# A change to a kernel

A Trainium2 kernel in raw Bass. Each change is traced through the code before it is run; then its result is given, and at the end why.

## The inputs

From the reference program:

~~~python
D_MODEL = 2048
BATCH = 1
SEQ = 256
DEPTH = 1
GMLP_CHUNK = 128
GMLP_GROUPS = 4
GMLP_GROUP_DIM = 128
GMLP_WIDTH = GMLP_GROUPS * GMLP_GROUP_DIM
DN_HEADS = 8
DN_HEAD_DIM = 128
DN_WIDTH = DN_HEADS * DN_HEAD_DIM
DN_CONV = 4
DN_CHUNK = 64
XA_HEADS = 4
XA_HEAD_DIM = 128
XA_WIDTH = XA_HEADS * XA_HEAD_DIM
N_MEM = 256
MIX_WIDTH = GMLP_WIDTH + DN_WIDTH + XA_WIDTH
EPS = 1e-6
SEG_WIDTHS = (GMLP_WIDTH, GMLP_WIDTH, GMLP_WIDTH,
              DN_WIDTH, DN_WIDTH, DN_WIDTH, DN_WIDTH, DN_HEADS, DN_HEADS,
              XA_WIDTH, XA_WIDTH)
IN_WIDTH = sum(SEG_WIDTHS)
SPLIT_POINTS = tuple(sum(SEG_WIDTHS[:i + 1]) for i in range(len(SEG_WIDTHS) - 1))
CHUNK = 64
Q_BLOCK = 2 * CHUNK
HEAD_DIM = 128
SB_HEADS = 8
FOX_HEADS = 8
SB_WIDTH = SB_HEADS * HEAD_DIM
FOX_WIDTH = FOX_HEADS * HEAD_DIM
IN_SPLITS = [SB_WIDTH, SB_WIDTH, SB_WIDTH,
             FOX_WIDTH, FOX_WIDTH, FOX_WIDTH,
             FOX_HEADS,
             D_MODEL, D_MODEL]
PEER_HEADS = 8
def setup_inputs(seed=0):
    out = dict(first_inputs(seed))
    for name, value in second_inputs(seed + 1).items():
        if name != "x":
            out[name + "_2"] = value
    return out
def setup_inputs(seed=0):
    import zlib
    import numpy as np
    out = dict(_drawn_inputs(seed))
    spreads = {}
    factors = {'mem_norm_g': 4.917,
     'norm_mix_gain_2': 2.681,
     'norm_final_gain_2': 7.358,
     'norm_ffn_gain_2': 4.768}
    for name, (base, spread) in spreads.items():
        noise = np.random.default_rng([zlib.crc32(name.encode()), seed]).standard_normal(out[name].shape)
        drawn = base * np.exp(spread * noise) if base else spread * noise
        out[name] = __import__('jax').numpy.asarray(drawn.astype(out[name].dtype))
    for name, factor in factors.items():
        out[name] = (out[name] * factor).astype(out[name].dtype)
    return out
~~~

## The kernel

This version passes the check below. Parts that the changes do not touch are left out, as marked.

~~~python
import concourse.bass as bass
from concourse import mybir
from concourse.alu_op_type import AluOpType as ALU
from contextlib import ExitStack
F32 = mybir.dt.float32
F32R = mybir.dt.float32r
U32 = mybir.dt.uint32
ACT = mybir.ActivationFunctionType
AX = mybir.AxisListType.X
P = 128
D = 2048
KT = D // P
S = 256
TT = S // P
# ... lines 15 to 23 left out
LEVELS = 6
TAPS = 4
TOPK = 16
# ... lines 27 to 33 stand in the diff
U_KV = 0
U_IN = U_KV + KV_UNITS
U_OUT = U_IN + IN_UNITS
# ... lines 37 to 39 left out
U_Q = U_OUT2 + OUT_UNITS
U_EXP = U_Q + OUT_UNITS
U_END = U_EXP + EXPERT_CHUNKS * CHUNK_UNITS
# ... lines 43 to 49 stand in the diff
    import numpy as np
    a, b = np.arange(P)[:, None], np.arange(P)[None, :]
    same = (a // CHUNK) == (b // CHUNK)
# ... lines 53 to 63 left out
def first_unit(kind, e):
    return U_EXP + KT * ORDER.index((kind, e))
# ... lines 66 to 80 left out
def program(nc, ap, out, g_dram):
    ctx = ExitStack()
    with ctx:
        base = [16512]
        def at(name, shape, off, dt=F32):
            return nc.alloc_sbuf_tensor_at(name, shape, dt, offset=off)
        def take(nbytes):
            off = base[0]
            base[0] += (nbytes + 31) // 32 * 32
            assert base[0] <= 229344, base[0]
            return off
        def sem(name):
# ... lines 93 to 100 stand in the diff
        xhi = at("xhi", [P, KT, S], o_hi, F32R)
        xlo = at("xlo", [P, KT, S], o_lo, F32R)
        take(64)
        o_whi = take(16 * K)
        whi = at("whi", [P, 4, HALF, P], o_whi, F32R)
        wlo = at("wlo", [P, 4, HALF, P], take(16 * K), F32R)
        cst = at("cst", [P, NCONST, P], take(NCONST * 512))
        gains = at("gains", [P, 6, KT], take(6 * KT * 4))
# ... lines 109 to 112 left out
        rstd = at("rstd", [P, S], take(S * 4))
        o_A = base[0]
        assert all((o - o_whi) % 1024 == 1024 - 64 for o in (o_T, o_hi, o_lo, o_A))
        A = lambda k: o_A + int(k * K)
        def c(n):
            return cst[:, n, :]
        ab_bias, a_log, f_bias, eps = small[:, 16:32], small[:, 32:40], small[:, 40:48], small[:, 9:10]
        ident = c(IDENT)
# ... lines 121 to 144 left out
        red = at("red", [P, S], A(64.5))
# ... lines 146 to 169 left out
        sm = A(64.5)
# ... lines 171 to 198 left out
        fcol = at("fcol", [P, TT, 8], sm + 192)
        f8 = at("f8", [8, S], sm + 128 + K)
        ft8 = at("ft8", [8, S], sm + 128 + K)
        cf8 = at("cf8", [8, S], sm + 128 + 2 * K)
        skt = at("skt", [P, 16, P], A(48))
# ... lines 204 to 212 stand in the diff
        tl = at("tl", [P, 8, TOPK], A(60.5), U32)
# ... lines 214 to 220 stand in the diff
        gst = at("gst", [P, 2, P, 16], A(32))
        offs = (o_T, A(0), A(16))
        hidden = [at(f"hidden{n}", [P, KT, S], o) for n, o in enumerate(offs)]
# ... lines 224 to 240 stand in the diff
        hi_ready, lo_ready, pe_half = sem("hi_ready"), sem("lo_ready"), sem("pe_half")
        evac = [sem("evac0"), sem("evac1")]
        v_chain, a_chain = sem("v_chain"), sem("a_chain")
        cst_in, x_ld, tab_ld, out_st = (sem(n) for n in ("cst_in", "x_ld", "tab_ld", "out_st"))
        mem_ld = [sem(f"mem_ld{q}") for q in range(4)]
        norm_sq, norm_red, norm_sum, norm_std = (sem(n) for n in ("norm_sq", "norm_red", "norm_sum", "norm_std"))
# ... lines 247 to 249 left out
        def sg(name):
            if name not in signals:
                signals[name] = sem(name)
            return signals[name]
        def gated(e):
            up = hid_upper if e < EXPERT_CHUNKS - 2 else (xhi, xlo)[e % 2]
            return up, hid_lower[e % 3]
        GH = HEADS // 2
# ... lines 258 to 261 left out
        val = (banks[:, 6:8, :].rearrange("p b n -> p (b n)"), banks[:, 0:2, :].rearrange("p b n -> p (b n)"))
        scan_o, scan_ds, scan_ss = banks[:, 2, :], banks[:, 3:5, :].rearrange("p b n -> p (b n)"), banks[:, 5, :]
        def pq(g):
            two = banks[:, 6:8, :] if g % 2 == 0 else banks[:, 0:2, :]
            return two[:, 0, :], two[:, 1, :]
# ... lines 267 to 273 stand in the diff
                lead = i * 8 + (2 * (u0 + j) - 6)
                if not (isinstance(lead, int) and lead <= 0):
                    sp.wait_ge(lo_ready, lead)
                n = i * RING + j
                sp.dma_start(raw[:, j, :, :].rearrange("p k m -> p (k m)"),
# ... lines 279 to 284 left out
            sp.dma_start(cst[:], ap["consts"]).then_inc(cst_in, 16)
            load(ap["w_kv"], U_KV, 0, 1)
            sp.dma_start(X[:], ap["x"]).then_inc(x_ld, 16)
            sp.dma_start(cw[:], ap["conv"]).then_inc(cst_in, 16)
            sp.dma_start(wab[:], ap["w_abf"]).then_inc(cst_in, 16)
            sp.dma_start(small[:, 0:1], ap["dn_g"]).then_inc(cst_in, 16)
            sp.dma_start(small[:, 1:9], ap["gmlp_ln"]).then_inc(cst_in, 16)
            sp.dma_start(small[:, 16:48], ap["head_rows"]).then_inc(cst_in, 16)
# ... lines 293 to 298 left out
            sp.wait_ge(sg("xa_out"), 1)
            sp.dma_start(wst[:], ap["ws"]).then_inc(tab_ld, 16)
            sp.dma_start(bs_row[:], ap["bs"]).then_inc(tab_ld, 16)
# ... lines 302 to 306 left out
            stream(ap["w_br"], BR_UNITS, U_BR)
            stream(ap["w_out2"], OUT_UNITS, U_OUT2)
            sp.wait_ge(sg("merged"), KT // 2)
# ... lines 310 to 320 stand in the diff
                with pool.Fori(u0 // RING, u1 // RING) as i:
                    for j in range(RING):
                        for h in range(2):
                            s = (2 * j + h) % 4
                            pool.wait_ge(hi_ready, i * 8 + (2 * j + h + 1))
                            pool.tensor_tensor(wlo[:, s, :, :], raw[:, j, h * HALF:(h + 1) * HALF, :],
                                               whi[:, s, :, :].bitcast(F32), ALU.subtract).then_inc(lo_ready, 1)
# ... lines 328 to 333 left out
        def _(act):
            step = Chain(act, a_chain)
            def conv_unit(i, u0, d):
                j = d % RING
                act.wait_ge(raw_in[j], i * 16 + 16 * ((u0 + d) // RING + 1))
                for h in range(2):
                    lead = i * 8 + (2 * (u0 + d) + h - 3)
                    if not (isinstance(i, int) and lead <= 0):
                        act.wait_ge(pe_half, lead)
                    act.activation(whi[:, (2 * j + h) % 4, :, :], raw[:, j, h * HALF:(h + 1) * HALF, :],
                                   ACT.Copy).then_inc(hi_ready, 1)
            def segment(u0, n, body=None, first=False, after=None):
                def run(i):
                    for j in range(RING):
                        if u0 + j + 1 < U_END or not isinstance(i, int):
                            conv_unit(i, u0, j + 1)
                        if body:
                            body(i, j, u0)
                        if after and j in after:
                            after[j]()
                if after is not None:
                    assert n == RING
                    return run(0)
                if first:
                    run(0)
                with act.Fori(1 if first else 0, n // RING) as i:
                    run(i)
            def into(dst, func):
                def body(i, j, u0):
                    act.wait_ge(pe_half, i * 8 + (2 * (u0 + j) + 2))
                    act.activation(dst[:, bass.ds(i * RING + j, 1), :], unit_ps[:, j % 2:j % 2 + 1, 0:S], func
                                   ).then_inc(evac[j % 2], 1)
                return body
            def wait_units(u):
                act.wait_ge(evac[0], u // 2)
                act.wait_ge(evac[1], u // 2)
            def norm_squares(n, src, ready, dst=T16):
# ... lines 371 to 376 stand in the diff
                    act.wait_ge(evac[u % 2], (u0 + u) // 2 + 1)
                    act.activation(bhi[:, u, :], X[:, u, :], ACT.Copy, scale=gain(u)).then_inc(sg("res_hi"), 1)
                    if second is not None:
                        act.activation(sq2[:, u, :], X[:, u, :], ACT.Square, scale=second(u))
                    act.activation(T16[:, u, :], X[:, u, :], ACT.Square).then_inc(sg("res_sq"), 1)
            def rsqrt_of(dst, sums, n):
                step(act.activation(dst, sums, ACT.Ln, scale=1.0 / n, bias=eps))
                return act.activation(dst, dst, ACT.Exp, scale=-0.5)
            def norm_root(n, dst=rstd):
                act.wait_ge(norm_sum, n + 1)
                rsqrt_of(dst[:], psf[:, 0:S], D).then_inc(norm_std, 1)
            def upper_quarter(q, ready, src=T16, dst=xhi):
                act.wait_ge(*ready)
                act.activation(dst[:, 4 * q:4 * q + 4, :], src[:, 4 * q:4 * q + 4, :], ACT.Copy).then_inc(lin_hi, 1)
            def upper(ready, src=T16, dst=xhi):
# ... lines 392 to 422 left out
            for n in range(8):
                act.activation(xa_p[:, n, :], psf[:, 1024 + n * S:1024 + (n + 1) * S], ACT.Exp, bias=nx[:, n:n + 1],
                               accum_out=rs[:, n:n + 1]).then_inc(sg("xa_exp"), 1)
# ... lines 426 to 535 left out
            for g in range(2):
                act.wait_ge(sg("fx_max"), g + 1)
                for n in range(2 * GH):
                    src = za_g[g][:, n * P:(n + 1) * P] if n < GH else za_g[g][:, GH * P + (n - GH) * S:GH * P + (n - GH + 1) * S]
                    col = slice(2 * GH * g + n, 2 * GH * g + n + 1)
                    act.activation(src, src, ACT.Exp, bias=nfx[:, col], accum_out=rfx[:, col]).then_inc(sg("fx_exp"), 1)
            for g in range(2):
                act.wait_ge(sg("fx_pt_mm"), g + 1)
                act.activation(zb_g[g], at_banks[g][:, 0:SCORES], ACT.Copy).then_inc(sg("fx_pt"), 1)
# ... lines 545 to 554 left out
            def gather(g16):
                b = g16 % 2
                if g16 >= 2:
                    act.wait_ge(sg(f"gate_store{b}"), g16 // 2 * 16)
                    act.wait_ge(sg("gated_first"), g16 - 1)
                for q in range(4):
                    act.wait_ge(sg("gate_mm"), g16 * 16 + (4 * q + 4))
                    act.activation(gst[:, b, :, 4 * q:4 * q + 4].rearrange("p e t -> p t e"),
                                   ps[:, q, :].rearrange("p (t e) -> p t e", t=4), ACT.Copy).then_inc(sg("gate_out"), 1)
# ... lines 564 to 569 stand in the diff
                else:
                    act.wait_ge(sg("gated_first"), S // ONEHOTS)
                    for b in range(2):
# ... lines 573 to 611 stand in the diff
                    load_gates(EXPERT_CHUNKS - 2)
                    quarter(3, {})
                elif kind == "up":
# ... lines 615 to 618 left out
                    segment(u0 + 4, 12)
                elif e == EXPERT_CHUNKS - 3:
# ... lines 621 to 642 stand in the diff
            def gain_col(gain, k):
                return gains[:, gain, k:k + 1]
            def scale_tiles(ks, src, gain, by, dst, done):
                for k in ks:
                    ins = dve.scalar_tensor_tensor(dst[:, k, :], src[:, k, :], gain(k), by[:], ALU.mult, ALU.mult)
                    if done is not None and k % 4 == 3:
                        ins.then_inc(done, 1)
            def lower_quarter(n, q, src=T16, hi=xhi, lo=xlo):
                dve.wait_ge(lin_hi, 4 * n + q + 1)
                dve.tensor_tensor(lo[:, 4 * q:4 * q + 4, :], src[:, 4 * q:4 * q + 4, :],
                                  hi[:, 4 * q:4 * q + 4, :].bitcast(F32), ALU.subtract).then_inc((lin_lo, lin_lo2)[q // 2], 1)
# ... lines 654 to 656 left out
            def residual_tiles(n, u0, gain, two=False):
                for u in range(OUT_UNITS):
                    dve.wait_ge(pe_half, 2 * (u0 + u) + 2)
                    dve.tensor_tensor(X[:, u, :], unit_ps[:, u % 2, 0:S], X[:, u, :], ALU.add).then_inc(evac[u % 2], 1)
# ... lines 661 to 677 left out
            def segment(u0, n, body):
                with dve.Fori(0, n // RING) as i:
                    for j in range(RING):
                        dve.wait_ge(pe_half, i * 8 + (2 * (u0 + j) + 2))
                        body(i, j).then_inc(evac[j % 2], 1)
# ... lines 683 to 691 left out
            def tile_sum(dst, src, done=None):
                ins = dve.tensor_reduce(dst, src.rearrange("p k n -> p n k"), AX, ALU.add)
                step(ins) if done is None else ins.then_inc(done, 1)
# ... lines 695 to 698 left out
            def add_to_x(i, j):
                return dve.tensor_tensor(blk(X, i, j), unit_ps[:, j % 2:j % 2 + 1, 0:S], blk(X, i, j), ALU.add)
# ... lines 701 to 874 left out
            dve.scalar_tensor_tensor(rstd[:], psf[:, 512:512 + S], 1.0 / D, rstd[:], ALU.mult, ALU.add).then_inc(sg("mean_sq"), 1)
# ... lines 876 to 950 left out
            with dve.Fori(0, BR_UNITS // 2) as i:
                ga = sga[:, bass.ds(i * 2, 2), :].rearrange("p a n -> p (a n)")
                gb = sgb[:, bass.ds(i * 2, 2), :].rearrange("p a n -> p (a n)")
                dve.wait_ge(pe_half, i * 4 + (2 * U_BR + 2))
                dve.tensor_tensor(ga, unit_ps[:, 0, :], ga, ALU.mult).then_inc(evac[0], 1)
                dve.wait_ge(pe_half, i * 4 + (2 * U_BR + 4))
                dve.tensor_tensor(gb, unit_ps[:, 1, :], gb, ALU.mult).then_inc(evac[1], 1)
                dve.wait_ge(evac[1], i + (U_BR // 2 + 1))
                dve.tensor_tensor(ga, ga, gb, ALU.add).then_inc(sg("merged"), 1)
            lower(L_MERGED, sga)
            residual_tiles(1, U_OUT2, lambda k: gain_col(G_FFN, k))
            dve.wait_ge(norm_std, N_X3 + 1)
# ... lines 963 to 968 left out
            def top16(vals, idx, src):
                work = rest[:, 0:src.shape[-1]]
                step(dve.max(vals[:, 0:8], src))
                step(dve.max_index(idx[:, 0:8], vals[:, 0:8], src))
# ... lines 973 to 1006 stand in the diff
                    ins.then_inc(sg("gate_arg"), 1)
                else:
                    step(ins)
            dve.wait_ge(sg("gate_exp"), 1)
            for t in range(TT):
# ... lines 1012 to 1014 left out
                dve.tensor_tensor(g3, g3, gs[:].unsqueeze(2).broadcast_to([P, 8, TOPK]), ALU.mult).then_inc(sg("picked"), 1)
# ... lines 1016 to 1021 left out
            def onehots(g16):
                for b8 in range(0, ONEHOTS, 8):
# ... lines 1024 to 1038 stand in the diff
            onehots(0)
            for g16 in range(1, S // ONEHOTS):
                onehots(g16)
                gate_first(g16 - 1)
            gate_first(S // ONEHOTS - 1)
            def gate_quarter(e, q):
                upper, lower_ = gated(e)
                if q == 0 and e == 0:
# ... lines 1047 to 1054 stand in the diff
                    elif e:
                        dve.wait_ge(pe_half, 2 * (first_unit("down", e - 1) + KT))
                ks = slice(4 * q, 4 * q + 4)
                h = hidden[e % 3][:, ks, :]
                h4 = h.rearrange("p a (g n) -> p a g n", g=16)
# ... lines 1060 to 1095 stand in the diff
                return nc.tensor.matmul(o, lhsT, rhs, start=start, stop=stop, **k)
            beats = [0]
            def pause(k, z):
# ... lines 1099 to 1103 left out
            def unit_body(u, j, hi, lo, par, paired=False, fresh=None, between=None, paused=False):
                s0 = (2 * j) % 4
                o = unit_ps[:, j % 2, :]
                if not (isinstance(par, int) and par == 0):
                    pe.wait_ge(evac[j % 2], par)
                for h in range(2):
                    def tile(k):
                        return k + HALF * (j % 2) if paired else k + HALF * h
                    def upper_x(k):
                        if fresh is not None and k % 4 == 0:
                            pe.wait_ge(*fresh(tile(k) // 4)[0])
                    def lower_x(k):
                        if fresh is not None and k % 4 == 0:
                            pe.wait_ge(*fresh(tile(k) // 4)[1])
# ... lines 1118 to 1132 left out
                    def with_lower_w(stop):
                        pe.wait_ge(lo_ready, u * 2 + (2 * j + h + 1))
# ... lines 1135 to 1143 left out
                    z.then_inc(pe_half, 1)
                    if between is not None and h == 0:
                        between()
            def split(n):
                return lambda q: ((lin_hi, 4 * n + q + 1), ((lin_lo, lin_lo2)[q // 2], 2 * n + q % 2 + 1))
            def tiles(n):
                return lambda q: ((sg("res_hi"), KT * n + 4 * q + 4), (sg("res_lo"), KT * n + 4 * q + 4))
            def gates_of(e):
# ... lines 1152 to 1199 stand in the diff
                    z = mm(psf[:, 0:S], ones, halves[:, h, :], h == 0, h == 1)
                z.then_inc(norm_sum, 1)
            def tile_sums(reds, squares, two=False):
                pe.wait_ge(norm_red, reds)
                mm(psf[:, 0:S], ones, red[:], True, False)
                if two:
                    mm(psf[:, 512:512 + S], ones, red_sq2, True, False)
                for k in range(12, KT):
                    pe.wait_ge(*squares(k))
                    z = mm(psf[:, 0:S], ones, T16[:, k, :], False, k == KT - 1)
                    if two:
                        z = mm(psf[:, 512:512 + S], ones, sq2[:, k, :], False, k == KT - 1)
                z.then_inc(norm_sum, 1)
            def by_tile(n):
                return lambda k: (sg("res_sq"), KT * n + k + 1)
            def tr(o, i, idn=None):
                return nc.tensor.transpose(o, i, ident if idn is None else idn)
# ... lines 1217 to 1378 left out
            last = lambda h: h % 4 == 3
# ... lines 1380 to 1435 left out
            def wait_units(u):
                pe.wait_ge(evac[0], u // 2)
                pe.wait_ge(evac[1], u // 2)
# ... lines 1439 to 1500 left out
                weighted_values(g, sg("wv_mm"))
            segment(U_BR, BR_UNITS, paired=True, fresh=split(L_ATT))
            segment(U_OUT2, OUT_UNITS, fresh=split(L_MERGED))
# ... lines 1504 to 1515 stand in the diff
                for t in range(TT):
                    for a in range(3):
                        z = tr(psf[:, 2048 + (4 * t + a) * P:2048 + (4 * t + a + 1) * P], picks[:, t, a, :])
                z.then_inc(sg("picks_t"), 1)
            def gates(g16):
                for q in range(4):
                    if g16:
                        pe.wait_ge(sg("gate_out"), g16 * 4 + (q - 3))
                    if q % 2 == 0:
                        pe.wait_ge(sg("oh2"), g16 * 2 + (q // 2 + 1))
                    for b in range(4 * q, 4 * q + 4):
                        pe.wait_ge(sg("oh"), g16 * 16 + (b + 1))
# ... lines 1528 to 1553 stand in the diff
    from concourse.bass_utils import run_bass_kernel_spmd
    def units(w):
        k, n = w.shape
        return w.reshape(k // P, P, n // P, P).transpose(2, 1, 0, 3).reshape(n // P, P, k)
# ... lines 1558 to 1566 left out
    w2 = x["w_in_2"][0]
    cuts2 = np.cumsum([0] + [1024] * 6 + [8, 2048, 2048])
    qa, ka, va, qb, kb, vb, fl, ga, gb = (w2[:, cuts2[i]:cuts2[i + 1]] for i in range(9))
# ... lines 1570 to 1584 stand in the diff
        "dn_g": x["dn_norm_g"][0].reshape(P, 1),
        "gmlp_ln": np.concatenate([column(x["gmlp_ln_g"][0]), column(x["gmlp_ln_b"][0])], 1),
        "ws": x["gmlp_ws"][0].transpose(2, 0, 1),
        "bs": x["gmlp_bs"][0].reshape(1, GROUPS * P),
# ... lines 1589 to 1596 left out
        "w_exp": np.concatenate([(up if kind == "up" else down)[e] for kind, e in ORDER]),
    }
# ... lines 1599 to 1607 stand in the diff
~~~

## The check

Each version is built for the chip and then run in the instruction-level simulator with its race detector on. The run must end, and the outputs must be finite and agree with the reference within bounds. A version can fail by a data race, a semaphore race, a deadlock, NaN or inf, wrong values, a read of memory that it has not written, or a refusal by the build. The simulator fills memory that was never written with NaN and refuses most reads of bytes that still belong to an earlier tile.

## Change 1, to the kernel above

~~~diff
--- before.py
+++ after.py
@@ -27,7 +27,9 @@
 RING = 4
 HALF = KT // 2
 ONEHOTS = 16
-GATE_GROUPS = (0,) + (1, 1, 1, 2) * 3 + (1, 0, 0)
+PAIRS = TOPK + 7 * 8 + 8
+GATE_START = 7
+GATE_GROUPS = (0,) * GATE_START + (1, 1, 0) * 8 + (0,)
 KV_UNITS, IN_UNITS, OUT_UNITS, IN2_UNITS, BR_UNITS = 8, 52, KT, 80, KT // 2 * 2
 EXPERT_CHUNKS = 8
 CHUNK_UNITS = 2 * KT
@@ -43,7 +45,7 @@
 AHEAD = 3
 IDENT, ONES, TRI_LE, TRI_LT, TRI_GT, C64_LE, C64_GT, IOTA, LEVEL0 = range(9)
 NCONST = LEVEL0 + LEVELS
-G_MEM, G_LN, G_FINAL, G_MIX, G_FFN = range(5)
+G_MEM, G_LN, G_FINAL, G_MIX, G_FFN, G_OUT = range(6)
 N_MEM, N_X, N_X1, N_X3, N_OUT = range(5)
 L_MEM, L_X, L_MIXED, L_IN2, L_ATT, L_MERGED, L_EXP = range(7)
 def shape_constants():
@@ -93,8 +95,7 @@
             return ctx.enter_context(nc.semaphore(name))
         K = 1024
         raw = at("raw", [P, RING, KT, P], take(32 * K))
-        o_X = take(16 * K)
-        X = at("X", [P, KT, S], o_X)
+        X = at("X", [P, KT, S], take(16 * K))
         o_T = take(16 * K)
         T16 = at("T16", [P, KT, S], o_T)
         o_hi, o_lo = take(16 * K), take(16 * K)
@@ -204,9 +205,11 @@
         picks = at("picks", [P, TT, 3, P], A(24))
         sc = at("sc", [P, TT, 16, P], A(32))
         cand = at("cand", [P, 8, S], A(48))
+        pairs = at("pairs", [P, 8, PAIRS], A(48))
+        over = at("over", [P, 8, TOPK], A(62.125))
+        tail = at("tail", [P, 8, TOPK], A(62.625))
         v16 = at("v16", [P, 16, TOPK], A(56))
         i16 = at("i16", [P, 16, TOPK], A(57), U32)
-        if16 = at("if16", [P, 16, TOPK], A(58))
         ts = at("ts", [P, 8, TOPK], A(59))
         ti = at("ti", [P, 8, TOPK], A(59.5), U32)
         th = at("th", [P, 8, TOPK], A(60), U32)
@@ -214,7 +217,7 @@
         thf = at("thf", [P, 8, TOPK], A(61))
         tlf = at("tlf", [P, 8, TOPK], A(61.5))
         gs = at("gs", [P, 8], A(62))
-        rest = at("rest", [P, 2 * P], A(63))
+        rest = at("rest", [P, P], A(63.25))
         sel = at("sel", [P, 3, S], A(64.25))
         oh1 = at("oh1", [P, ONEHOTS, P], A(48))
         oh2 = at("oh2", [P, ONEHOTS, P], A(56))
@@ -224,17 +227,13 @@
         hid_lower = [at(f"hid_lower{n}", [P, KT, S], o, F32R) for n, o in enumerate(offs)]
         hid_upper = at("hid_upper", [P, KT, S], A(48), F32R)
         gch = at("gch", [P, 16, KT, 16], A(32))
-        Xt = at("Xt", [P, 4, TT, 4 * P], o_X)
-        gain_row = at("gain_row", [P, 4, 4 * P], A(16))
-        sq_out = at("sq_out", [P, 4, TT, 4 * P], o_T)
-        Xg = at("Xg", [P, 4, TT, 4 * P], A(32))
-        ssq = at("ssq", [P, TT, 4], sm)
-        rfin = at("rfin", [P, TT], sm + 32)
         banks = ctx.enter_context(nc.psum_tensor("banks", [P, 8, 512], F32))
         unit_ps = banks[:, 0:2, :]
         ps = banks[:, 2:8, :]
         psf = ps.rearrange("p b n -> p (b n)")
-        down_ps = lambda G, t: banks[:, 2 + 2 * (G % 2) + t, :]
+        iota_ps = banks[:, 7, 3 * P:4 * P]
+        first_ps = banks[:, 7, 2 * P:3 * P]
+        index_ps = banks[:, 7, 0:2 * P]
         ps_a = banks[:, 4:8, :].rearrange("p b n -> p (b n)")
         ps_b = banks[:, 0:4, :].rearrange("p b n -> p (b n)")
         raw_in = [sem(f"raw_in{r}") for r in range(RING)]
@@ -267,7 +266,7 @@
         block = ctx.enter_context(nc.Block())
         @block.sync
         def _(sp):
-            sp.dma_start(gains[:, 0:5, :], ap["gains"]).then_inc(sg("gains_in"), 16)
+            sp.dma_start(gains[:], ap["gains"]).then_inc(sg("gains_in"), 16)
             for q in range(4):
                 sp.dma_start(mem_in[:, 4 * q:4 * q + 4, :], ap["mem"][:, 4 * q:4 * q + 4, :]).then_inc(mem_ld[q], 16)
             def load(src, u0, i, j):
@@ -310,11 +309,6 @@
             sp.dma_start(skt[:], ap["sub_keys"]).then_inc(tab_ld, 16)
             stream(ap["w_q"], OUT_UNITS, U_Q)
             stream(ap["w_exp"], EXPERT_CHUNKS * CHUNK_UNITS, U_EXP)
-            rows_of = out.rearrange("(t p) (q n) -> q p t n", p=P, n=4 * P)
-            for q, sem_, n in ((0, sg("fin_act"), TT), (2, sg("fin_dve"), TT), (1, sg("fin_act"), 2 * TT), (3, sg("fin_dve"), 2 * TT)):
-                sp.wait_ge(sem_, n)
-                sp.dma_start(rows_of[q], Xg[:, q, :, :]).then_inc(out_st, 16)
-            sp.wait_ge(out_st, 4 * 16)
         @block.gpsimd
         def _(pool):
             def lower(u0, u1):
@@ -371,6 +365,21 @@
                 for q in range(4):
                     act.wait_ge(*ready[q])
                     act.activation(dst[:, 4 * q:4 * q + 4, :], src[:, 4 * q:4 * q + 4, :], ACT.Square).then_inc(norm_sq, 1)
+            def residual_segment(n, u0):
+                def squares(k0, n):
+                    act.activation(T16[:, k0:k0 + n, :], X[:, k0:k0 + n, :], ACT.Square).then_inc(norm_sq, 1)
+                segment(u0, 8)
+                wait_units(u0 + 4)
+                squares(0, 4)
+                segment(u0 + 8, 4)
+                wait_units(u0 + 8)
+                squares(4, 4)
+                segment(u0 + 12, 4, after={})
+                wait_units(u0 + 12)
+                squares(8, 4)
+                for k in range(12, KT):
+                    act.wait_ge(evac[k % 2], (u0 + k) // 2 + 1)
+                    squares(k, 1)
             def residual_tiles(u0, gain, second=None):
                 for u in range(OUT_UNITS):
                     conv_unit(0, u0, u + 1)
@@ -564,6 +573,11 @@
                 act.wait_ge(sg("gate_out"), g16 * 4 + 4)
                 act.dma_start(g_dram[g16],
                               gst[:, b, :, :].rearrange("p e t -> p (e t)")).then_inc(sg(f"gate_store{b}"), 16)
+            def upper_halves():
+                act.wait_ge(sg("gated_first"), S // ONEHOTS)
+                act.wait_ge(sg("gate_mm"), S)
+                for q in range(4):
+                    act.activation(hid_upper[:, 4 * q:4 * q + 4, :], hidden[0][:, 4 * q:4 * q + 4, :], ACT.Copy).then_inc(sg("hid_hi"), 1)
             def load_gates(e):
                 if e > 1:
                     act.wait_ge(sg("gates_used"), 4 * (e - 1))
@@ -573,39 +587,30 @@
                         act.wait_ge(sg(f"gate_store{b}"), 8 * 16)
                 act.dma_start(gch[:], g_dram[:, :, e * (KT * 16):(e + 1) * (KT * 16)].rearrange("g p n -> p g n")
                               ).then_inc(sg("gate_in"), 16)
+            scf = sc[:].rearrange("p t a n -> p (t a n)")
+            for n in range(8):
+                act.wait_ge(sg("key_scores"), n + 1)
+                act.activation(scf[:, n * 512:(n + 1) * 512], ps[:, n % 5, :], ACT.Copy).then_inc(sg("key_out"), 1)
             def exp_gates():
                 act.wait_ge(sg("gate_arg"), 1)
                 g3 = picks[:, :, 2, :]
                 act.activation(g3, g3, ACT.Exp).then_inc(sg("gate_exp"), 1)
-            def token_rows(q):
-                act.wait_ge(sg("xt_mm"), q + 1)
-                for t in range(TT):
-                    act.activation(Xt[:, q, t, :], down_ps(q, t), ACT.Copy).then_inc(sg("xt_out"), 1)
-            def load_gain():
-                act.wait_ge(pe_half, 2 * (first_unit("down", EXPERT_CHUNKS - 3) + KT))
-                act.dma_start(gain_row[:], ap["gain_row"]).then_inc(sg("gain_row"), 16)
-            def squares(q):
-                act.wait_ge(sg("down_out"), TT * (4 * (EXPERT_CHUNKS - 1) + q + 1))
-                for t in range(TT):
-                    act.activation(sq_out[:, q, t, :], Xt[:, q, t, :], ACT.Square, accum_out=ssq[:, t, q:q + 1]).then_inc(sg("ssq"), 1)
             for kind, e in ORDER:
                 u0 = first_unit(kind, e)
                 gelu = into(hidden[e % 3], ACT.Gelu_apprx_tanh) if kind == "up" else None
                 quarter = lambda q, after: segment(u0 + 4 * q, 4, gelu and into_at(hidden[e % 3], 4 * q), after=after)
                 into_at = lambda dst, k0: into(dst[:, k0:k0 + 4, :], ACT.Gelu_apprx_tanh)
-                if (kind, e) == ("up", 1):
-                    quarter(0, {2: lambda: token_rows(0), 3: lambda: token_rows(1)})
-                    quarter(1, {})
-                    quarter(2, {2: lambda: token_rows(2), 3: lambda: token_rows(3)})
-                    quarter(3, {3: exp_gates})
-                elif (kind, e) == ("up", 2):
-                    done = 0
+                if (kind, e) in (("up", 1), ("up", 2)):
                     for q in range(4):
                         after = {}
                         for j in range(4):
-                            n = GATE_GROUPS[4 * q + j]
-                            after[j] = lambda g0=done, n=n: [gather(g) for g in range(g0, g0 + n)]
-                            done += n
+                            n = KT * (e - 1) + 4 * q + j
+                            if n == GATE_START - 1:
+                                after[j] = exp_gates
+                            elif GATE_GROUPS[n]:
+                                after[j] = lambda g=sum(GATE_GROUPS[:n]): gather(g)
+                            elif n == 2 * KT - 1:
+                                after[j] = upper_halves
                         quarter(q, after)
                 elif (kind, e) == ("up", EXPERT_CHUNKS - 1):
                     segment(u0, 12, gelu)
@@ -621,22 +626,14 @@
                     segment(u0, 12)
                     quarter(3, {0: lambda: load_gates(EXPERT_CHUNKS - 1)})
                 elif e == EXPERT_CHUNKS - 2:
-                    segment(u0, 4)
-                    quarter(1, {1: load_gain})
-                    segment(u0 + 8, 8)
+                    segment(u0, KT)
                 else:
-                    quarter(0, {})
-                    for q in range(1, 4):
-                        quarter(q, {})
-                        squares(q - 1)
-                    squares(3)
-            act.wait_ge(sg("mean_sq"), 2)
-            rsqrt_of(rfin[:], rfin[:], D).then_inc(norm_std, 1)
-            act.wait_ge(norm_std, N_OUT + 1)
-            act.wait_ge(sg("xg"), 6)
-            for q in range(2):
-                for t in range(TT):
-                    act.activation(Xg[:, q, t, :], Xg[:, q, t, :], ACT.Copy, scale=rfin[:, t:t + 1]).then_inc(sg("fin_act"), 1)
+                    residual_segment(N_OUT, u0)
+            norm_root(N_OUT)
+            for q in range(4):
+                act.wait_ge(sg("result"), q + 1)
+                act.dma_start(out[:, 4 * q:4 * q + 4, :], T16[:, 4 * q:4 * q + 4, :]).then_inc(out_st, 16)
+            act.wait_ge(out_st, 4 * 16)
         @block.vector
         def _(dve):
             step = Chain(dve, v_chain)
@@ -973,34 +970,42 @@
                 step(dve.match_replace(work, vals[:, 0:8], src, -3.0e38))
                 step(dve.max(vals[:, 8:16], work))
                 step(dve.max_index(idx[:, 8:16], vals[:, 8:16], work))
-            scf = sc[:].rearrange("p t a n -> p (t a n)")
-            for n in range(8):
-                dve.wait_ge(sg("key_scores"), n + 1)
-                dve.tensor_copy(scf[:, n * 512:(n + 1) * 512], ps[:, n % 6, :]).then_inc(sg("key_out"), 1)
-            dve.wait_ge(sg("key_out"), 8)
             heads = lambda t: t.rearrange("p (h k) -> p h k", h=8)
             for t in range(TT):
                 for hp in range(16):
+                    if hp % 4 == 0:
+                        dve.wait_ge(sg("key_out"), 4 * t + hp // 4 + 1)
                     top16(v16[:, hp, :], i16[:, hp, :], sc[:, t, hp, :])
-                step(dve.tensor_copy(if16[:], i16[:]))
+                if t == 0:
+                    dve.wait_ge(sg("iota"), 1)
                 v4_ = v16[:].rearrange("p (h two) k -> p h two k", two=2)
-                i4_ = if16[:].rearrange("p (h two) k -> p h two k", two=2)
+                step(dve.tensor_copy(index_ps, i16[:].rearrange("p a k -> p (a k)")))
+                i4_ = index_ps.rearrange("p (h two k) -> p h two k", two=2, k=TOPK)
+                first, second = first_ps.rearrange("p (h k) -> p h k", h=8), v4_[:, :, 1, :]
+                step(dve.tensor_copy(first, v4_[:, :, 0, :]))
+                dve.tensor_tensor(pairs[:, :, 0:TOPK], first[:, :, 0:1].broadcast_to([P, 8, TOPK]), second, ALU.add)
+                dve.tensor_tensor(pairs[:, :, TOPK:PAIRS - 8].rearrange("p h (i j) -> p h i j", j=8),
+                                  first[:, :, 1:8].unsqueeze(3).broadcast_to([P, 8, 7, 8]),
+                                  second[:, :, 0:8].unsqueeze(2).broadcast_to([P, 8, 7, 8]), ALU.add)
+                step(dve.tensor_tensor(pairs[:, :, PAIRS - 8:PAIRS], first[:, :, 8:TOPK], second[:, :, 0:1].broadcast_to([P, 8, 8]), ALU.add))
                 for h in range(8):
-                    step(dve.tensor_tensor(cand[:, h, :].rearrange("p (i j) -> p i j", i=TOPK),
-                                           v4_[:, h, 0, :].unsqueeze(2).broadcast_to([P, TOPK, TOPK]),
-                                           v4_[:, h, 1, :].unsqueeze(1).broadcast_to([P, TOPK, TOPK]), ALU.add))
-                for h in range(8):
-                    top16(ts[:, h, :], ti[:, h, :], cand[:, h, :])
-                step(dve.tensor_scalar(th[:], ti[:], 4, None, ALU.logical_shift_right))
-                step(dve.tensor_scalar(tl[:], ti[:], 15, None, ALU.bitwise_and))
+                    top16(ts[:, h, :], ti[:, h, :], pairs[:, h, :])
+                step(dve.tensor_scalar(th[:], ti[:], 3, None, ALU.logical_shift_right))
+                step(dve.tensor_scalar(tl[:], ti[:], 7, None, ALU.bitwise_and))
                 step(dve.tensor_copy(thf[:], th[:]))
                 step(dve.tensor_copy(tlf[:], tl[:]))
-                iota16 = cst[:, IOTA, 0:TOPK].unsqueeze(1).broadcast_to([P, P, TOPK])
+                step(dve.scalar_tensor_tensor(over[:], thf[:], float(PAIRS // 8 - 1), tlf[:], ALU.is_equal, ALU.mult))
+                step(dve.tensor_scalar(tail[:], thf[:], 1.0, 8.0, ALU.is_equal, ALU.mult))
+                step(dve.tensor_scalar(thf[:], thf[:], -1.0, 0.0, ALU.add, ALU.max))
+                step(dve.tensor_tensor(tlf[:], tlf[:], over[:], ALU.subtract))
+                step(dve.tensor_tensor(thf[:], thf[:], over[:], ALU.add))
+                step(dve.tensor_tensor(tlf[:], tlf[:], tail[:], ALU.add))
+                iota16 = iota_ps[:, 0:TOPK].unsqueeze(1).broadcast_to([P, P, TOPK])
                 c3 = cand[:].rearrange("p h (k j) -> p (h k) j", j=TOPK)
                 c4 = cand[:].rearrange("p h (k j) -> p h k j", j=TOPK)
                 for half, pos in enumerate((thf, tlf)):
                     step(dve.tensor_tensor(c3, iota16, pos[:].rearrange("p h k -> p (h k)").unsqueeze(2).broadcast_to([P, P, TOPK]), ALU.is_equal))
-                    step(dve.tensor_tensor(c4, c4, i4_[:, :, half, :].unsqueeze(2).broadcast_to([P, 8, TOPK, TOPK]), ALU.mult))
+                    step(dve.tensor_tensor(c4, i4_[:, :, half, :].unsqueeze(2).broadcast_to([P, 8, TOPK, TOPK]), c4, ALU.mult))
                     step(dve.tensor_reduce(picks[:, t, half, :], c3, AX, ALU.add))
                 ins = dve.tensor_tensor(heads(picks[:, t, 2, :]), ts[:], ts[:, :, 0:1].broadcast_to([P, 8, TOPK]), ALU.subtract)
                 if t == TT - 1:
@@ -1024,15 +1029,16 @@
                     if g16:
                         dve.wait_ge(sg("gate_mm"), g16 * ONEHOTS + (b8 + 8 - ONEHOTS))
                     row = sel[:, 1, g16 * ONEHOTS + b8:g16 * ONEHOTS + b8 + 8]
-                    dve.tensor_tensor(oh2[:, b8:b8 + 8, :], c(IOTA).unsqueeze(1).broadcast_to([P, 8, P]),
+                    dve.tensor_tensor(oh2[:, b8:b8 + 8, :], iota_ps.unsqueeze(1).broadcast_to([P, 8, P]),
                                       row.unsqueeze(2).broadcast_to([P, 8, P]), ALU.is_equal).then_inc(sg("oh2"), 1)
                     for b in range(b8, b8 + 8):
                         col = lambda a: sel[:, a, g16 * ONEHOTS + b:g16 * ONEHOTS + b + 1]
-                        dve.tensor_scalar(oh1[:, b, :], c(IOTA), col(0), col(2), ALU.is_equal, ALU.mult).then_inc(sg("oh"), 1)
+                        dve.tensor_scalar(oh1[:, b, :], iota_ps, col(0), col(2), ALU.is_equal, ALU.mult).then_inc(sg("oh"), 1)
             def gate_first(g16):
                 if g16 == 0:
-                    dve.wait_ge(evac[0], (U_EXP + KT) // 2)
-                    dve.wait_ge(evac[1], (U_EXP + KT) // 2)
+                    u = first_unit("up", 0)
+                    dve.wait_ge(evac[0], (u + KT) // 2)
+                    dve.wait_ge(evac[1], (u + KT) // 2)
                 dve.wait_ge(sg("gate_out"), g16 * 4 + 4)
                 h = hidden[0][:, :, g16 * ONEHOTS:(g16 + 1) * ONEHOTS]
                 dve.tensor_tensor(h, h, gst[:, g16 % 2, 0:KT, :], ALU.mult).then_inc(sg("gated_first"), 1)
@@ -1047,8 +1053,9 @@
                     dve.wait_ge(sg("gated_first"), S // ONEHOTS)
                     dve.wait_ge(sg("gate_mm"), S)
                 elif q == 0:
-                    dve.wait_ge(evac[0], (U_EXP + KT * (e + 1)) // 2)
-                    dve.wait_ge(evac[1], (U_EXP + KT * (e + 1)) // 2)
+                    u = first_unit("up", e)
+                    dve.wait_ge(evac[0], (u + KT) // 2)
+                    dve.wait_ge(evac[1], (u + KT) // 2)
                     dve.wait_ge(sg("gate_in"), 16 * e)
                     if e >= EXPERT_CHUNKS - 2:
                         dve.wait_ge(pe_half, 2 * (first_unit("up", EXPERT_CHUNKS - 1) + KT))
@@ -1060,36 +1067,33 @@
                 if e:
                     dve.tensor_tensor(h4, h4, gch[:, :, ks, :].rearrange("p g a n -> p a g n"), ALU.mult).then_inc(sg("gates_used"), 1)
                     dve.wait_ge(sg("gates_used"), 4 * (e - 1) + q + 1)
-                step(dve.tensor_copy(upper[:, ks, :], h))
+                if e:
+                    step(dve.tensor_copy(upper[:, ks, :], h))
+                else:
+                    dve.wait_ge(sg("hid_hi"), q + 1)
                 dve.tensor_tensor(lower_[:, ks, :], h, upper[:, ks, :].bitcast(F32), ALU.subtract).then_inc(sg("hid_lo"), 1)
-            def add_group(e, q):
-                dve.wait_ge(pe_half, 2 * (first_unit("down", e) + 4 * q + 4))
-                for t in range(TT):
-                    dve.tensor_tensor(Xt[:, q, t, :], down_ps(4 * e + q, t), Xt[:, q, t, :], ALU.add).then_inc(sg("down_out"), 1)
-            dve.wait_ge(sg("xt_out"), 4 * TT)
             for e in range(EXPERT_CHUNKS):
+                u0 = first_unit("down", e)
                 if e < EXPERT_CHUNKS - 2:
                     for q in range(4):
                         gate_quarter(e, q)
-                for q in range(4):
-                    if EXPERT_CHUNKS - 3 <= e < EXPERT_CHUNKS - 1:
+                if e < EXPERT_CHUNKS - 3:
+                    segment(u0, KT, add_to_x)
+                elif e == EXPERT_CHUNKS - 1:
+                    for k in range(KT):
+                        dve.wait_ge(pe_half, 2 * (u0 + k) + 2)
+                        dve.tensor_tensor(X[:, k, :], unit_ps[:, k % 2, 0:S], X[:, k, :], ALU.add).then_inc(evac[k % 2], 1)
+                        if k == 13:
+                            dve.wait_ge(norm_sq, 8 + 3)
+                            tile_sum(red[:], T16[:, 0:12, :], norm_red)
+                else:
+                    for q in range(4):
                         gate_quarter(e + 1, q)
-                    add_group(e, q)
-                    if e == EXPERT_CHUNKS - 1 and q < 3:
-                        if q == 0:
-                            dve.wait_ge(sg("gain_row"), 16)
-                        dve.wait_ge(sg("down_out"), TT * (4 * e + q + 1))
-                        for t in range(TT):
-                            dve.tensor_tensor(Xg[:, q, t, :], Xt[:, q, t, :], gain_row[:, q, :], ALU.mult).then_inc(sg("xg"), 1)
-            dve.wait_ge(sg("ssq"), 4 * TT)
-            dve.tensor_reduce(rfin[:], ssq[:], AX, ALU.add).then_inc(sg("mean_sq"), 1)
+                        for j in range(4):
+                            dve.wait_ge(pe_half, 2 * (u0 + 4 * q + j) + 2)
+                            add_to_x(q, j).then_inc(evac[j % 2], 1)
             dve.wait_ge(norm_std, N_OUT + 1)
-            dve.wait_ge(sg("xg"), 6)
-            for t in range(TT):
-                dve.tensor_scalar(Xg[:, 2, t, :], Xg[:, 2, t, :], rfin[:, t:t + 1], None, ALU.mult).then_inc(sg("fin_dve"), 1)
-            for t in range(TT):
-                dve.scalar_tensor_tensor(Xg[:, 3, t, :], Xt[:, 3, t, :], rfin[:, t:t + 1], gain_row[:, 3, :], ALU.mult, ALU.mult
-                                         ).then_inc(sg("fin_dve"), 1)
+            scale_tiles(range(KT), X, lambda k: gain_col(G_OUT, k), rstd, T16, sg("result"))
         @block.tensor
         def _(pe):
             def mm(o, lhsT, rhs, start=True, stop=True, **k):
@@ -1152,48 +1156,12 @@
                 return lambda q: ((sg("hid_lo"), 4 * e + q + 1),) * 2
             def unit(u, hi=xhi, lo=xlo, fresh=None, between=None):
                 unit_body(u - u % 2, u % 2, hi, lo, u // 2, False, fresh, between)
-            def segment(u0, n, paired=False, hi=xhi, lo=xlo, fresh=None, between=None, par=None):
-                par = u0 // 2 if par is None else par
+            def segment(u0, n, paired=False, hi=xhi, lo=xlo, fresh=None, between=None):
                 for j in range(2):
-                    unit_body(u0, j, hi, lo, par, paired, fresh if j == 0 or paired else None, between if j == 0 else None, j == 1)
+                    unit_body(u0, j, hi, lo, u0 // 2, paired, fresh if j == 0 or paired else None, between if j == 0 else None, j == 1)
                 with pe.Fori(1, n // 2) as i:
                     for j in range(2):
-                        unit_body(i * 2 + u0, j, hi, lo, i + par, paired)
-            def token_rows(q):
-                if q == 0:
-                    pe.wait_ge(sg("key_out"), 8)
-                if q >= 2:
-                    pe.wait_ge(sg("xt_out"), TT * (q - 1))
-                for t in range(TT):
-                    for n in range(4):
-                        z = tr(down_ps(q, t)[:, n * P:(n + 1) * P], X[:, 4 * q + n, t * P:(t + 1) * P])
-                z.then_inc(sg("xt_mm"), 1)
-            def down(e):
-                hi, lo = gated(e)
-                u0 = first_unit("down", e)
-                for g in range(4):
-                    G = 4 * e + g
-                    if G >= 2:
-                        pe.wait_ge(sg("down_out"), TT * (G - 1))
-                    for kq in range(4):
-                        u = u0 + 4 * g + kq
-                        if g == 0:
-                            pe.wait_ge(sg("hid_lo"), 4 * e + kq + 1)
-                        for h in range(2):
-                            s = (2 * u + h) % 4
-                            wh, wl = (w[:, s, :, :].rearrange("p k m -> p (k m)") for w in (whi, wlo))
-                            def products(x, w, last=False):
-                                for k in range(2):
-                                    for t in range(TT):
-                                        z = mm(down_ps(G, t), x[:, 4 * kq + 2 * h + k, t * P:(t + 1) * P], w[:, k * 4 * P:(k + 1) * 4 * P],
-                                               start=w is wh and x is hi and kq == 0 and h == 0 and k == 0,
-                                               stop=last and kq == 3 and h == 1 and k == 1)
-                                return z
-                            pe.wait_ge(hi_ready, 2 * u + h + 1)
-                            products(hi, wh)
-                            products(lo, wh)
-                            pe.wait_ge(lo_ready, 2 * u + h + 1)
-                            products(hi, wl, True).then_inc(pe_half, 1)
+                        unit_body(i * 2 + u0, j, hi, lo, i + u0 // 2, paired)
             def norm_sums(n, halves):
                 for h in range(2):
                     pe.wait_ge(norm_red, 2 * n + h + 1)
@@ -1504,12 +1472,13 @@
             segment(U_Q, OUT_UNITS, False, bhi, blo, tiles(1), lambda: tile_sums(7, by_tile(1)))
             wait_units(U_EXP)
             pe.wait_ge(tab_ld, 48)
+            mm(iota_ps, ident, c(IOTA)).then_inc(sg("iota"), 1)
             for n in range(8):
-                if n >= 6:
-                    pe.wait_ge(sg("key_out"), n - 5)
+                if n >= 5:
+                    pe.wait_ge(sg("key_out"), n - 4)
                 for b in range(4):
                     t, hp = n // 4, 4 * (n % 4) + b
-                    z = mm(ps[:, n % 6, b * P:(b + 1) * P], T16[:, hp, t * P:(t + 1) * P], skt[:, hp, :])
+                    z = mm(ps[:, n % 5, b * P:(b + 1) * P], T16[:, hp, t * P:(t + 1) * P], skt[:, hp, :])
                 z.then_inc(sg("key_scores"), 1)
             def transpose_picks():
                 pe.wait_ge(sg("picked"), TT)
@@ -1528,26 +1497,21 @@
                         mm(ps[:, q, (b % 4) * P:(b % 4 + 1) * P], oh2[:, b, :], oh1[:, b, :]).then_inc(sg("gate_mm"), 1)
             for kind, e in ORDER:
                 u0 = first_unit(kind, e)
-                if (kind, e) == ("up", 2):
-                    g16 = 0
-                    for n, groups in enumerate(GATE_GROUPS):
-                        unit_body(u0 + n - n % 2, n % 2, xhi, xlo, (U_EXP + 2 * KT + n) // 2)
-                        if n == 0:
+                if (kind, e) in (("up", 1), ("up", 2)):
+                    for n in range(KT):
+                        unit_body(u0 + n - n % 2, n % 2, xhi, xlo, (u0 + n) // 2)
+                        m = KT * (e - 1) + n
+                        if m == GATE_START - 1:
                             transpose_picks()
-                        for _ in range(groups):
-                            gates(g16)
-                            g16 += 1
-                elif (kind, e) == ("up", 1):
-                    token_rows(0)
-                    token_rows(1)
-                    segment(u0, 8, par=(U_EXP + KT) // 2)
-                    token_rows(2)
-                    token_rows(3)
-                    segment(u0 + 8, 8, par=(U_EXP + KT) // 2 + 4)
+                        if GATE_GROUPS[m]:
+                            gates(sum(GATE_GROUPS[:m]))
                 elif kind == "up":
-                    segment(u0, KT, fresh=split(L_EXP) if e == 0 else None, par=(U_EXP + KT * e) // 2)
+                    segment(u0, KT, fresh=split(L_EXP) if e == 0 else None)
+                elif e < EXPERT_CHUNKS - 1:
+                    segment(u0, KT, False, *gated(e), gates_of(e))
                 else:
-                    down(e)
+                    segment(u0, KT, False, *gated(e), gates_of(e))
+                    tile_sums(8, lambda k: (norm_sq, 8 + 3 + (k - 11)))
 def kernel(**inputs):
     import numpy as np
     import concourse.bacc as bacc
@@ -1570,15 +1534,14 @@
     br = np.stack([x["w_branch_a_2"][0], x["w_branch_b_2"][0]])
     br = br.reshape(2, KT // 2, P, KT // 2, 2, P).transpose(3, 0, 2, 4, 1, 5).reshape(BR_UNITS, P, D)
     up = units(x["expert_u_2"][0].T).reshape(EXPERT_CHUNKS, KT, P, D)
-    down = x["expert_v_2"][0].reshape(EXPERT_CHUNKS, 4, 4, P, 4, 4 * P).transpose(0, 4, 1, 3, 2, 5).reshape(EXPERT_CHUNKS, KT, P, D)
+    down = x["expert_v_2"][0].reshape(EXPERT_CHUNKS, KT, P, KT, P).transpose(0, 3, 2, 1, 4).reshape(EXPERT_CHUNKS, KT, P, D)
     small = np.stack([x["dn_dt_bias"][0], np.zeros(8, np.float32), x["dn_a_log"][0], x["b_forget_2"][0]])
     arrays = {
         "mem": features(x["mem"][0]),
         "x": features(x["x"][0]),
         "consts": shape_constants(),
         "gains": np.stack([column(x[n].reshape(-1)) for n in
-                           ("mem_norm_g", "ln_g", "final_g", "norm_mix_gain_2", "norm_ffn_gain_2")], 1),
-        "gain_row": np.broadcast_to(x["norm_final_gain_2"].reshape(1, 4, 4 * P), (P, 4, 4 * P)),
+                           ("mem_norm_g", "ln_g", "final_g", "norm_mix_gain_2", "norm_ffn_gain_2", "norm_final_gain_2")], 1),
         "conv": x["conv_w"][0].reshape(TAPS, 24, P).transpose(2, 1, 0),
         "w_abf": np.concatenate([da, db, fl], 1).reshape(KT, P, 24).transpose(1, 0, 2),
         "head_rows": np.broadcast_to(small.reshape(1, 32), (P, 32)),
@@ -1599,9 +1562,9 @@
     arrays = {k: np.ascontiguousarray(v) for k, v in arrays.items()}
     nc = bacc.Bacc("TRN2", target_bir_lowering=False, num_devices=1)
     ap = {k: nc.dram_tensor(f"in_{k}", v.shape, mybir.dt.from_np(v.dtype), kind="ExternalInput").ap() for k, v in arrays.items()}
-    out = nc.dram_tensor("out", (S, D), F32, kind="ExternalOutput").ap()
+    out = nc.dram_tensor("out", (P, KT, S), F32, kind="ExternalOutput").ap()
     g_dram = nc.dram_tensor("gates", (16, P, P * 16), F32, kind="Internal").ap()
     program(nc, ap, out, g_dram)
     r = run_bass_kernel_spmd(nc, [{f"in_{k}": v for k, v in arrays.items()}], core_ids=[0])
     y = r.results[0]["out"]
-    return y.reshape(1, S, D)
+    return y.transpose(2, 1, 0).reshape(1, S, D)
~~~

### Trace

1. Hunks in order.
 - Constants: `PAIRS` = 16+56+8 = 80, `GATE_GROUPS` is 32 entries spread over up 1 and up 2.
 - `G_OUT` and a sixth gains row; `X` no longer has `o_X`.
 - Buffers: `pairs` A(48), `over`, `tail`, `rest` moved and halved; `if16`, `Xt`, `Xg`, `gain_row`, `sq_out`, `ssq`, `rfin` removed.
 - PSUM names `iota_ps`, `first_ps`, `index_ps`, all in bank 7; `down_ps` removed.
 - sp: the output DMA is removed.
 - ACT: `residual_segment`, `upper_halves`, key-score copies moved here, new gate schedule, output DMA.
 - DVE: `top16` over 80 pairs, `key_out` waits split per four heads, iota from PSUM, `add_to_x` for down.
 - PE: uniform segments, iota matmul, key scores over five banks, plain final `tile_sums`.
 - Host: down layout, gains, output shape.

2. Do 80 pairs cover the top 16? A pair (i, j) can be in the top 16 only if (i+1)(j+1) ≤ 16. Row 0 has all 16 j, rows 1 to 7 have j 0 to 7, rows 8 to 15 have j = 0. All are covered. Decoding: n=5 gives th 0, so (0,5). n=12 gives th 1, tl 4; tail 8, thf 0, so (0,12). n=16 gives th 2, so (1,0). n=71 gives th 8, tl 7, so (7,7). n=75 gives th 9, tl 3; over 3, thf 8+3, tlf 0, so (11,0). The values are right.

3. Scratch bytes. `gs` ends at 62.03 K; `over` is 62.125 to 62.625; `tail` to 63.125; `rest` 63.25 to 63.75; `sel` from 64.25. No overlap. `rest` is 128 wide; the sources are 128 and 80 wide.

4. PSUM operands of DVE. `pairs` takes `first` (PSUM) with `second` (SBUF); the `c4` product takes `i4_` (PSUM) with `c4` (SBUF); `iota16` meets `pos` in SBUF. The Trainium skill's PSUM page allows one tensor input from PSUM, and each instruction has one. Writes there are F32, a 4-byte dtype.

5. Does iota survive in bank 7? It occupies columns 384 to 511. Key scores use `n % 5`, banks 2 to 6. `transpose_picks` at t=1 writes psf 2560 to 2943, which is bank 7 columns 0 to 383; that overwrites index and first, which are finished, and leaves 384 on. Gates use banks 2 to 5. A first_mm clears bits, not data, so iota stays. PE writes bank 7 only after `picked` reaches 2, when DVE has completed its reads there.

6. Key-score semaphores. ACT increments `key_out` after each copy; PE for n=5 waits `key_out` ≥ 1, n=6 waits 2, n=7 waits 3. Bank n%5 is then free. No cycle: ACT waits `key_scores` n+1 and PE's first five need nothing from ACT.

7. DVE waits, t=0: hp=0 waits 1, hp=4 waits 2, hp=8 waits 3, hp=12 waits 4. At t=1 the waits are 5 to 8. The old code had `dve.wait_ge(sg("key_out"), 8)` before any of this. What else did that wait guard? `skt = at("skt", [P, 16, P], A(48))` takes 16·128·4 = 8192 bytes, A(48) to A(56). `pairs` takes A(48) to A(50.5), and `cand` all of A(48) to A(56). So both lie on the sub-keys.

8. Who still reads `skt` when DVE writes there at t=0? PE's loop reads `skt[:, hp, :]` with hp = 4·(n%4)+b for n = 0 to 7, so n=4 to 7 read all sixteen heads a second time. DVE at t=0 has passed `key_out` ≥ 4, which is ACT's copy of n=3, which required `key_scores` ≥ 4, which is PE's n=3. Nothing there waits for n=4 to 7.

9. Could another wait close it? `dve.wait_ge(sg("iota"), 1)` is incremented by the matmul issued before n=0, so it says nothing of n=4. The `step` chain is DVE's own `v_chain`. `top16` as printed holds five stepped DVE instructions and no wait on PE. PE's own waits (`key_out` ≥ 1, 2, 3) hold PE behind ACT, not DVE behind PE. So the write of `pairs[:, :, 0:TOPK]` at t=0 and PE's n=4 read of `skt[:, 0:4, :]` are unordered, and the `cand` writes against n=5 to 7 likewise. By typical timing PE finishes long before 80 DVE instructions do, so values probably come out right, but no semaphore orders them.

10. Un-stepped `tensor_tensor` writes of `pairs`: the third is stepped, and the skill's VectorE page has the next op start only after the pipe empties, so the third's completion covers them.

11. Gate schedule. m=6: ACT runs `exp_gates`, PE transposes. m=7 g=0, m=8 g=1, m=10 g=2, and the last pair is m=28, 29 giving g=14, 15. m=31 runs `upper_halves`, which waits 16 `gated_first` and 256 `gate_mm` before writing `hid_upper` over `oh1`/`oh2`. That is ordered.

12. Evac counts. Down units now increment `evac[j % 2]` in DVE, so every unit counts and `u0 // 2` is the right base; PE's unit u+2 waits for unit u's evacuation, which serialises increments by ACT and DVE.

13. The tail. `residual_segment` makes three quarter squares and four single ones. Taking `norm_sq` at 8 before them (earlier users are partly left out), DVE's wait for 11 and PE's 8+3+(k−11) for k=12 to 15, which are 12 to 15, agree. `T16` shares o_T with `hid_lower[0]`, which down 6 reads; squares begin after four units of down 7 are evacuated, so those reads are over. `scale_tiles` writes `T16` after `norm_std`, which follows PE's reads. Each output quarter waits `result` q+1.

14. Weighing: the arithmetic, PSUM placement and tail hold. The fault is the split `key_out` wait, which lets DVE write `pairs`/`cand` over `skt` with PE's reads for n=4 to 7 unordered. It is met during the routing, before anything later, and a detector working on ordering should report it whatever the timing. The forecast is a data race on A(48); the remaining doubt is whether the detector sees it when the accesses are far apart in time.

Verdict before the run: it fails with a data race (chance of passing: 17 in 100).

### Result

The version failed with a data race.

~~~text
RaceCondition: Single-core race (core 0)
WRITE(pairs_148) without proper synchronization with prior op READ(skt_144) which is PE instruction #10707, but this WRITE is only synchronized with PE instructions through #10706.
Prior Instruction I-12242 :  PE Matmult out=[dt.float32@banks_set+3072:[[4096, 128], [1, 128]]] in=[dt.float32@skt_144_set:[[2048, 128], [1, 128]], dt.float32@T16_51_set+128:[[4096, 128], [1, 128]]] start_tensor_calc=True stop_tensor_calc=True tile_size=(128, 128) tile_position=(0, 0) 
Current Instruction I-5180 : DVE TensorTensor wait:S[v_chain]>=217 out=[dt.float32@pairs_148_set:[[640, 128], [80, 8], [1, 16]]] in=[dt.float32@banks_set+3840:[[4096, 128], [16, 8], [0, 16]], dt.float32@v16_151_set+16:[[256, 128], [32, 8], [1, 16]]] op=AluOpType.add 
~~~

## Trying a fix

Steps 7 to 9 found this fault. The prior read, `skt_144_set` with `T16_51_set+128` into `banks_set+3072`, is PE's first matmul of n=4 (#10707). The DVE write is the t=0 `pairs[:, :, 0:TOPK]`. A wait for `key_scores` 8 before it also covers n=5 to 7 and `cand`.

~~~diff
--- before.py
+++ after.py
@@ -979,4 +979,5 @@
                 if t == 0:
                     dve.wait_ge(sg("iota"), 1)
+                    dve.wait_ge(sg("key_scores"), 8)
                 v4_ = v16[:].rearrange("p (h two) k -> p h two k", two=2)
                 step(dve.tensor_copy(index_ps, i16[:].rearrange("p a k -> p (a k)")))
~~~

The eighth `key_scores` increment sits on the last matmul of n=7, so every read of `skt` precedes DVE's first write of `pairs` or `cand`. No cycle arises: PE needs `key_out` only up to 3, and ACT's copies wait on PE alone. The split `key_out` waits stay. The remaining risk is a second fault in the new gate schedule, the PSUM scratch or the tail, which the first stop may have hidden; their printed counts agree. Chance of passing: 82 in 100.

The patched version passed the check.

The run confirms that the wait closes the race on `skt` and that the forecast's worry, a second fault hidden by the first stop, was unfounded in the simulator; the patched version was not run on a chip. It cures the fault, and the split `key_out` waits stay. It stands a little early: the copies into `index_ps` and `first_ps` write only bank 7 and read `i16` and `v16`, which lie outside `skt`, and they now wait too. It could stand just before the first `pairs` write.

## Why change 1 failed

A wait on a semaphore orders only what precedes the increment that meets it. A write into a buffer laid over another must therefore be ordered after the last read of the other, here for example by a wait on the increment attached to PE's last read of `skt`, or through a chain of waits. Before the change, DVE made the key-score copies itself and waited for `key_scores` up to 8 before the last of them, so its later writes of `cand` came after PE's last key-score matmul. The change moved the copies and those waits to ACT. A wait for `key_out` 8 would then have ordered DVE through ACT's last copy, but at t=0 DVE waits only for 4.

The Trainium skill's overview page calls unsynchronised access to one memory a real hazard, so a chip is not protected. Whether DVE would overtake PE there was not run: sixteen `top16` calls come first.

The trace in hindsight. Steps 7 to 9 decided it.

Step 5 is false in "PE writes bank 7 only after `picked` reaches 2, when DVE has completed its reads there": the iota matmul writes bank 7 earlier, ordered by the `iota` wait, and `onehots` reads `iota_ps` there later. The order before `onehots` rests on left-out lines.

Step 10 omits the page's caveat that an op which is not held starts earlier. Step 13 assumes `norm_sq` 8 from lines partly left out.

The patched version's pass bears on these points in the simulator only.

To carry over. When waits are moved to another engine, or a wait for the last count is split into progressive waits, check which overwritten buffer the old waits also guarded: here `pairs` and `cand` over `skt`, still read by PE for the second token tile.
